# A change to a kernel

A Trainium2 kernel in Tile. Each change is traced through the code before it is run; then its result is given, and at the end why.

## The inputs

From the reference program:

~~~python
D_MODEL = 1024
BATCH = 1
SEQ = 256
DEPTH = 1
D_FF = 2816
EPS = 1e-6
N_HEADS_MLA = 16
QK_NOPE = 64
QK_ROPE = 32
QK_HEAD = QK_NOPE + QK_ROPE
V_HEAD = 64
Q_LORA = 384
KV_LORA = 256
ROPE_BASE = 10000.0
Q_BLOCK = 128
D_INNER = 2 * D_MODEL
SSM_HEAD_DIM = 64
SSM_HEADS = D_INNER // SSM_HEAD_DIM
SSM_GROUPS = 4
D_STATE = 128
CONV_WIDTH = 5
CHUNK = 128
XBC_DIM = D_INNER + 2 * SSM_GROUPS * D_STATE
IN_SPLITS = (Q_LORA, KV_LORA, QK_ROPE, D_INNER, XBC_DIM, SSM_HEADS, SSM_HEADS, D_MODEL, D_MODEL)
IN_DIM = sum(IN_SPLITS)
kernel_name = "hybrid_mla_bissd_macaron_block"
~~~

The reference program's inputs, by name, type and shape:

~~~text
x: float32 [1, 256, 1024]
positions: int32 [1, 256]
ffn1_norm: float32 [1, 1024]
ffn1_w_gate: float32 [1, 1024, 2816]
ffn1_w_up: float32 [1, 1024, 2816]
ffn1_w_down: float32 [1, 2816, 1024]
mix_norm: float32 [1, 1024]
w_in: float32 [1, 1024, 7904]
q_a_norm: float32 [1, 384]
w_q_b: float32 [1, 384, 1536]
kv_a_norm: float32 [1, 256]
w_kv_b: float32 [1, 256, 2048]
q_head_norm: float32 [1, 96]
k_head_norm: float32 [1, 96]
conv_w: float32 [1, 5, 1, 3072]
conv_b: float32 [1, 3072]
a_log_fwd: float32 [1, 32]
a_log_bwd: float32 [1, 32]
dt_bias_fwd: float32 [1, 32]
dt_bias_bwd: float32 [1, 32]
d_skip: float32 [1, 32]
ssm_norm: float32 [1, 2048]
w_attn_branch: float32 [1, 1024, 1024]
w_ssm_branch: float32 [1, 2048, 1024]
w_out: float32 [1, 1024, 1024]
ffn2_norm: float32 [1, 1024]
ffn2_w_gate: float32 [1, 1024, 2816]
ffn2_w_up: float32 [1, 1024, 2816]
ffn2_w_down: float32 [1, 2816, 1024]
~~~

## The kernel

This version passes the check below. Parts that the changes do not touch are left out, as marked.

~~~python
from contextlib import ExitStack
import numpy as np
import concourse.bass as bass
import concourse.tile as tile
from concourse import mybir
F32 = mybir.dt.float32
F32R = mybir.dt.float32r
I32 = mybir.dt.int32
AF = mybir.ActivationFunctionType
ALU = mybir.AluOpType
PSUM = bass.MemoryType.PSUM
P = 128
T = 256
DM = 1024
DFF = 2816
KD = DM // P
KF = DFF // P
EPS = 1e-6
RAWB, WB = 4, 4
NMM, NPL, NG = 3, 2, 3
EB, PRB, QKB = 4, 2, 2
PREF = (8, 10, 12, 14, 16, 18)
WPRI = 50
A0, DA = -0.0991, 0.1594
S0, DS, SF = 0.0193, 0.182, 0.896
F0, FS = 0.3821, 0.0646
NH = 16
HD = 96
NOPE = 64
ROPE = 32
HG = 2
NHG = NH // HG
G = 4
CW = 5
RHD = float(np.sqrt(HD))
PI = float(np.float32(np.pi))
V_F1, V_MIX, V_F2, V_QA, V_KVA, V_SSM, V_DSK, V_CW, V_CB = 0, 8, 16, 24, 27, 29, 45, 61, 181
V_N = 205
R_DTB, R_AL, R_GQ, R_GK, R_IF = 0, 64, 128, 224, 320
R_N = 336
C_ID, C_TF, C_TB, C_S1, C_S2 = 0, 128, 256, 384, 448
C_N = 480
def _parts(value, bits, n):
    out = []
    rest = value
    for _ in range(n - 1):
        e = np.floor(np.log2(abs(rest)))
        q = 2.0 ** (e - bits + 1)
        part = np.floor(rest / q) * q
        out.append(float(part))
        rest -= part
    out.append(float(np.float32(rest)))
    return out
def build(ctx, tc, A, out, dbg=None):
    nc = tc.nc
    V, S, TE = nc.vector, nc.scalar, nc.tensor
    dbg = dbg or {}
    def pool(name, bufs=1, **kw):
        return tc.tile_pool(name=name, bufs=bufs, **kw)
    cp = ctx.enter_context(pool("const"))
    rawp = ctx.enter_context(pool("raw", RAWB))
    wp = ctx.enter_context(pool("w", WB))
# ... lines 63 to 65 left out
    def dump(name, ap):
        if name in dbg:
            nc.sync.dma_start(dbg[name], ap)
    def copy(dst, src, scale=1.0):
        S.activation(dst, src, AF.Copy, scale=scale)
    def tt(dst, a, b, op):
        V.tensor_tensor(out=dst, in0=a, in1=b, op=op)
    def stt(dst, a, s, b, op0, op1):
        V.scalar_tensor_tensor(out=dst, in0=a, scalar=s, in1=b, op0=op0, op1=op1)
    def ts(dst, a, s1, s2, op0, op1=None):
        if op1 is None:
            V.tensor_scalar(out=dst, in0=a, scalar1=s1, scalar2=None, op0=op0)
        else:
            V.tensor_scalar(out=dst, in0=a, scalar1=s1, scalar2=s2, op0=op0, op1=op1)
    class Piece:
        def __init__(self, hi, lo):
            self.hi, self.lo = hi, lo
    def wload(src, sizes, pri=WPRI, pl=None, pool_lo=()):
        o = 0
        res = []
        for i, s in enumerate(sizes):
            raw = rawp.tile([P, 1088], F32, tag="raw", name="raw")
            nc.sync.dma_start(raw[:, :s], src[:, o:o + s])
            hi = (pl or wp).tile([P, 1024 if pl else 1088], F32R, tag="whi", name="whi")
            lo = (pl or wp).tile([P, 1024 if pl else 1088], F32R, tag="wlo", name="wlo")
            with tc.high_priority(pri):
                copy(hi[:, :s], raw[:, :s])
                if i in pool_lo:
                    nc.gpsimd.tensor_tensor(out=lo[:, :s], in0=raw[:, :s], in1=hi[:, :s], op=ALU.subtract)
                else:
                    tt(lo[:, :s], raw[:, :s], hi[:, :s], ALU.subtract)
            res.append(Piece(hi, lo))
            o += s
        return res
    def split(hi, lo, src, scale=None):
        if scale is None:
            copy(hi, src)
            tt(lo, src, hi, ALU.subtract)
        else:
            copy(hi, src, scale)
            stt(lo, src, scale, hi, ALU.mult, ALU.subtract)
    def wstat(ps, pieces, xs, k0, first, last):
        ks = [(pc, j) for pc, j0, n in pieces for j in range(j0, j0 + n)]
        for i, (pc, j) in enumerate(ks):
            w = slice(j * P, (j + 1) * P)
            xh, xl = xs[:, k0 + i, 0], xs[:, k0 + i, 1]
            TE.matmul(ps, pc.hi[:, w], xh, start=first and i == 0, stop=False)
            TE.matmul(ps, pc.hi[:, w], xl, start=False, stop=False)
            TE.matmul(ps, pc.lo[:, w], xh, start=False, stop=last and i == len(ks) - 1)
    def wstat2(ps, pieces, xs, k0, first, last):
        ks = [(pc, j) for pc, j0, n in pieces for j in range(j0, j0 + n)]
        for i, (pc, j) in enumerate(ks):
            w = slice(j * P, (j + 1) * P)
            a, b = first and i == 0, last and i == len(ks) - 1
            if not a:
                TE.matmul(ps[:, 0], pc.lo[:, w], xs[:, k0 + i, 0], start=False, stop=False)
            TE.matmul(ps, pc.hi[:, w], xs[:, k0 + i], start=a, stop=b)
            if a:
                TE.matmul(ps[:, 0], pc.lo[:, w], xs[:, k0 + i, 0], start=False, stop=False)
    def rsqrt(y, v, n):
        t = sm.tile([P, 8], I32, tag="rs_t", name="rs_t")[:, :n]
        a = sm.tile([P, 8], F32, tag="rs_a", name="rs_a")[:, :n]
        w = sm.tile([P, 8], F32, tag="rs_w", name="rs_w")[:, :n]
        ts(t, v.bitcast(I32), 1, None, ALU.logical_shift_right)
        ts(y.bitcast(I32), t, -1.0, float(0x5F3759DF), ALU.mult, ALU.add)
        ts(w, v, -0.5, None, ALU.mult)
        for _ in range(3):
            tt(a, y, y, ALU.mult)
            tt(a, a, w, ALU.mult)
            stt(y, a, 1.5, y, ALU.add, ALU.mult)
    vec = cp.tile([P, V_N], F32, name="vec")
    row = cp.tile([P, R_N], F32, name="row")
    cst = cp.tile([P, C_N], F32, name="cst")
    x = xp.tile([P, KD, T], F32, name="x")
    nc.scalar.dma_start(vec, A["vec"])
    nc.sync.dma_start(x[:, 0:2], A["xt"][:, 0:2])
    nc.scalar.dma_start(x[:, 2:4], A["xt"][:, 2:4])
    nc.scalar.dma_start(x[:, 4:8], A["xt"][:, 4:8])
    ident = cst[:, C_ID:C_ID + P]
    triF = cst[:, C_TF:C_TF + P]
    triB = cst[:, C_TB:C_TB + P]
    ones = cp.tile([P, P], F32, name="ones")
    V.memset(ones, 1.0)
    halfpi = cp.tile([P, 1], F32, name="halfpi")
    V.memset(halfpi, PI / 2)
    def token_sums(psp, sq, tag):
        ps = psp.tile([P, 512], F32, tag=tag, name="ps_sum")
        for t in range(2):
            TE.matmul(ps[:, t:t + 1], sq[:, t * P:(t + 1) * P], ones[:, 0:1], start=True, stop=True)
        return ps[:, 0:2]
    def token_rows(psp, r, tag):
        dg = sm.tile([P, 2, P], F32, tag="diag", name="diag", bufs=1)
        for t in range(2):
            ts(dg[:, t], ident, r[:, t:t + 1], None, ALU.mult)
        ps = psp.tile([P, 512], F32, tag=tag, name="ps_rows")
        TE.matmul(ps[:, :T], ones, dg.rearrange("p a b -> p (a b)"), start=True, stop=True)
        return ps[:, :T]
    def norm_rows(psp, sq, n, tag):
        v = sm.tile([P, 2], F32, tag="nv", name="nv")
        r = sm.tile([P, 2], F32, tag="nr", name="nr")
        ts(v, token_sums(psp, sq, tag), 1.0 / n, EPS, ALU.mult, ALU.add)
        rsqrt(r, v, 2)
        return token_rows(psp, r, tag)
    def xn_tiles():
        return xnp.tile([P, KD, 2, T], F32R, tag="xs", name="xs")
    class Norm:
        def __init__(self, vcol):
            self.xs = xn_tiles()
            self.vcol = vcol
            self.acc = sm.tile([P, T], F32, tag="nacc", name="nacc", bufs=1)
            self.n = 0
        def add(self, k):
            self.scale(k)
            self.square(k)
        def scale(self, k):
            g = vec[:, self.vcol + k:self.vcol + k + 1]
            split(self.xs[:, k, 0], self.xs[:, k, 1], x[:, k], g)
        def square(self, k):
            if self.n == 0:
                S.activation(self.acc, x[:, k], AF.Square)
            else:
                sq = sm.tile([P, T], F32, tag="nsq", name="nsq", bufs=1)
                S.activation(sq, x[:, k], AF.Square)
                tt(self.acc, self.acc, sq, ALU.add)
            self.n += 1
        def finish(self, psp, tag):
            R = sm.tile([P, T], F32, tag="R", name="R", bufs=1)
            copy(R, norm_rows(psp, self.acc, DM, tag))
            return R
    def ffn(norm, wgu, wd, after, hook=None):
        with ExitStack() as es:
            hp = es.enter_context(pool("h", reuse_waits="tile"))
            ev = es.enter_context(pool("ev", 3, reuse_waits="tile"))
            ps_mm = es.enter_context(pool("ps_f", 3, space=PSUM, reuse_waits="tile"))
            ps_r = es.enter_context(pool("ps_fr", 2, space=PSUM, reuse_waits="tile"))
            hs = hp.tile([P, KF, 2, T], F32R, name="hs")
            R = None
            for f in range(KF):
                ps = ps_mm.tile([P, 2, 2, T], F32, tag="mm", name="ps_gu")
# ... lines 205 to 217 left out
                if R is None:
                    R = norm.finish(ps_r, "r")
                gu = ev.tile([P, 2, T], F32, tag="gu", name="gu")
# ... lines 221 to 223 left out
                sg = ev.tile([P, T], F32, tag="sg", name="sg")
# ... lines 225 to 227 left out
            for d in range(KD):
                ps = ps_mm.tile([P, 2, 2, T], F32, tag="mm", name="ps_d")[:, 0]
                for c in range(2):
                    pcs = wload(wd[d, c], [768, 640])
                    wstat2(ps, [(pcs[0], 0, 6), (pcs[1], 0, 5)], hs, 11 * c, c == 0, c == 1)
                for i in range(2):
                    stt(x[:, d], ps[:, i], 0.5, x[:, d], ALU.mult, ALU.add)
                after(d)
    CCq = cp.tile([P, 2, ROPE], F32, name="CCq")
    SSq = cp.tile([P, 2, ROPE], F32, name="SSq")
    CCk = cp.tile([P, 2, ROPE], F32, name="CCk")
    SSk = cp.tile([P, 2, ROPE], F32, name="SSk")
    gqk = cp.tile([P, NOPE], F32, name="gqk")
    sel1 = cp.tile([P, 64], F32R, name="sel1")
    sel2 = cp.tile([P, 32], F32R, name="sel2")
    eye = cp.tile([P, P], F32R, name="eye")
    msk4 = cp.tile([P, 4, P], F32R, name="msk4")
    msk = (msk4[:, 2:4], msk4[:, 0:2], msk4[:, 1:3])
    aneg = cp.tile([P, 64], F32, name="aneg")
    def tables():
        H = ROPE // 2
        pos = sm.tile([P, 2], I32, tag="pos", name="pos", bufs=1)
        nc.sync.dma_start(pos, A["pos"])
        nc.sync.dma_start(row, A["row"])
        V.tensor_copy(sel1, cst[:, C_S1:C_S1 + 64])
        V.tensor_copy(sel2, cst[:, C_S2:C_S2 + 32])
        V.tensor_copy(eye, ident)
        ts(msk4[:, 0], ones, 1.0, 2.0 ** 100, ALU.subtract, ALU.mult)
        ts(msk4[:, 1], triB, 1.0, 2.0 ** 100, ALU.subtract, ALU.mult)
        ts(msk4[:, 2], triF, 1.0, 2.0 ** 100, ALU.subtract, ALU.mult)
        ts(msk4[:, 3], ones, 1.0, 2.0 ** 100, ALU.subtract, ALU.mult)
        posf = sm.tile([P, 2], F32, tag="posf", name="posf", bufs=1)
        V.tensor_copy(posf, pos)
        def tmp(name):
            return sm.tile([P, 2, H], F32, tag=name, name=name, bufs=1)
        r, n1, n2, s = tmp("rp_r"), tmp("rp_n1"), tmp("rp_n2"), tmp("rp_s")
        for t in range(2):
            ts(r[:, t], row[:, R_IF:R_IF + H], posf[:, t:t + 1], None, ALU.mult)
        MAGIC = 12582912.0
        big = _parts(2 * np.pi * 2.0 ** 14, 9, 6)
        one = _parts(2 * np.pi, 9, 4)
        ts(n1, r, 1.0 / (2 * np.pi * 2.0 ** 14), MAGIC, ALU.mult, ALU.add)
        ts(n1, n1, MAGIC, None, ALU.subtract)
        for c in big[:3]:
            stt(r, n1, -c, r, ALU.mult, ALU.add)
        ts(n2, r, 1.0 / (2 * np.pi), MAGIC, ALU.mult, ALU.add)
        ts(n2, n2, MAGIC, None, ALU.subtract)
        for c in one[:2]:
            stt(r, n2, -c, r, ALU.mult, ALU.add)
        for c in big[3:]:
            stt(r, n1, -c, r, ALU.mult, ALU.add)
        for c in one[2:]:
            stt(r, n2, -c, r, ALU.mult, ALU.add)
        ts(r, r, -3.1415925, 3.1415925, ALU.max, ALU.min)
        sin, cos = tmp("rp_sin"), tmp("rp_cos")
        S.activation(sin, r, AF.Sin)
        stt(s, r, -1.0, r, ALU.mult, ALU.max)
        S.activation(cos, s, AF.Sin, bias=halfpi, scale=-1.0)
        for CC, SS, g0, f in ((CCq, SSq, R_GQ + NOPE, 1.0), (CCk, SSk, R_GK + NOPE, RHD)):
            g1 = row[:, g0:g0 + H].unsqueeze(1).to_broadcast([P, 2, H])
            g2 = row[:, g0 + H:g0 + 2 * H].unsqueeze(1).to_broadcast([P, 2, H])
            stt(CC[:, :, 0:H], cos, f, g1, ALU.mult, ALU.mult)
            stt(CC[:, :, H:], cos, f, g2, ALU.mult, ALU.mult)
            stt(SS[:, :, 0:H], sin, -f, g2, ALU.mult, ALU.mult)
            stt(SS[:, :, H:], sin, f, g1, ALU.mult, ALU.mult)
        stt(gqk, row[:, R_GQ:R_GQ + NOPE], RHD, row[:, R_GK:R_GK + NOPE], ALU.mult, ALU.mult)
        dump("CCq", CCq)
        dump("SSq", SSq)
    n1 = Norm(V_F1)
    nm = Norm(V_MIX)
    pre_es = ctx.enter_context(ExitStack())
    first, pre = [], []
    def hook(f):
        if f == 0:
            nc.sync.dma_start(cst, A["cst"])
            for k in range(KD):
                n1.square(k)
        elif f == 3:
            tables()
        elif f in PREF:
            c, j = divmod(PREF.index(f), 2)
            if not first:
                pre.append(pre_es.enter_context(pool("pre", len(PREF), side="right")))
            first.extend(wload(A["w_in0"][c, :, 1024 * j:1024 * j + 1024], [1024], 0, pre[0]))
    ffn(n1, A["w_gu1"], A["w_d1"], lambda d: nm.add(d), hook)
    dump("x1", x)
    with ExitStack() as es:
        mp = es.enter_context(pool("mix", reuse_waits="tile"))
        m0_es = es.enter_context(ExitStack())
        m0 = m0_es.enter_context(pool("m0", reuse_waits="tile"))
        ps_mm = es.enter_context(pool("ps_mm", NMM, space=PSUM, reuse_waits="tile"))
        ps_pl = es.enter_context(pool("ps_pl", NPL, space=PSUM, reuse_waits="tile"))
        ps_g = es.enter_context(pool("ps_g", NG, space=PSUM, reuse_waits="tile"))
        def gbank(name):
            return ps_g.tile([P, 512], F32, tag="g", name=name)
        cqh = mp.tile([P, 3, T], F32R, name="cqh")
        cql = mp.tile([P, 3, T], F32R, name="cql")
        ckh = mp.tile([P, 2, T], F32R, name="ckh")
        ckl = mp.tile([P, 2, T], F32R, name="ckl")
        smt = m0.tile([P, 2, P], F32, name="smt")
        R = None
        craw = []
        for c in range(3):
            pcs, first = first[:2], first[2:]
            ps = ps_mm.tile([P, 2, T], F32, tag="mm", name="ps_in0")
            for j in range(2):
                wstat(ps[:, j], [(pcs[j], 0, KD)], nm.xs, 0, True, True)
            if R is None:
                R = nm.finish(ps_g, "g")
            cr = m0.tile([P, 2, T], F32, tag="cr", name="cr", bufs=3)
            tt(cr, ps, R.unsqueeze(1).to_broadcast([P, 2, T]), ALU.mult)
            craw += [cr[:, 0], cr[:, 1]]
        pre_es.close()
        ss = es.enter_context(pool("ssd", reuse_waits="tile", side="right"))
        xs = xn_tiles()
        for k in range(KD):
            xr = m0.tile([P, T], F32, tag="xr", name="xr", bufs=2)
            stt(xr, x[:, k], vec[:, V_MIX + k:V_MIX + k + 1], R, ALU.mult, ALU.mult)
            split(xs[:, k, 0], xs[:, k, 1], xr)
        def latent(src, hi, lo, vcol, n):
            acc = sm.tile([P, T], F32, tag="nacc", name="lacc", bufs=1)
            for i, s in enumerate(src):
                if i == 0:
                    S.activation(acc, s, AF.Square)
                else:
                    sq = sm.tile([P, T], F32, tag="nsq", name="lsq", bufs=1)
# ... lines 354 to 356 left out
            v = mp.tile([P, 2], F32, name=f"v_{vcol}", tag=f"v_{vcol}")
# ... lines 358 to 361 left out
        rk = mp.tile([P, 2], F32, name="rk")
        rsqrt(rk, vk, 2)
        hc = mp.tile([P, 2, 2], F32, name="hc")
# ... lines 365 to 370 left out
        H = ROPE // 2
        kr = mp.tile([P, 2, ROPE], F32, name="kr")
        krs = m0.tile([P, 2, ROPE], F32, name="krs")
        kss = mp.tile([P, 2], F32, name="kss")
        tt(krs, kpe, kpe, ALU.mult)
        V.tensor_reduce(out=kss, in_=krs, axis=mybir.AxisListType.X, op=ALU.add)
# ... lines 377 to 379 left out
        tt(kr, kr, krs, ALU.add)
        ts(hc[:, 1], kss, EPS * HD, None, ALU.add)
        u = m0.tile([P, 2, 64], F32, name="dt_u")
        e = m0.tile([P, 2, 64], F32, name="dt_e")
        dt = mp.tile([P, 2, 64], F32, name="dt")
        tt(u, smt[:, :, 0:64], row[:, R_DTB:R_DTB + 64].unsqueeze(1).to_broadcast([P, 2, 64]), ALU.add)
        stt(e, u, -1.0, u, ALU.mult, ALU.max)
        S.activation(e, e, AF.Exp, scale=-1.0)
        S.activation(aneg, row[:, R_AL:R_AL + 64], AF.Exp)
        q = m0.tile([P, 2, 64], F32, name="dt_q")
        ts(q, e, 2.0, None, ALU.add)
        V.reciprocal(out=q, in_=q)
        tt(e, e, q, ALU.mult)
        tt(q, e, e, ALU.mult)
        pl = m0.tile([P, 2, 64], F32, name="dt_p")
        ts(pl, q, 1.0 / 17.0, None, ALU.mult)
        for c in (15.0, 13.0, 11.0, 9.0, 7.0, 5.0, 3.0):
            stt(pl, pl, 1.0 / c, q, ALU.add, ALU.mult)
# ... lines 398 to 400 left out
        da = m0.tile([P, 2, 64], F32, name="da")
        stt(da, dt, -1.0, aneg.unsqueeze(1).to_broadcast([P, 2, 64]), ALU.mult, ALU.mult)
        dump("dt", dt)
        sgt = m0.tile([P, 2, P], F32, name="sgt")
        ts(sgt[:, 0], triF, 1.0, None, ALU.subtract)
        ts(sgt[:, 1], triB, 1.0, None, ALU.subtract)
        pa = gbank("ps_acs")
        for o, c, m in ((0, 0, sgt[:, 0]), (0, 1, triF), (32, 0, triB), (32, 1, sgt[:, 1])):
            TE.matmul(pa[:, c * 64 + o:c * 64 + o + 32], m, da[:, c, o:o + 32], start=True, stop=True)
        acs = mp.tile([P, 2, 64], F32, name="acs")
        V.tensor_copy(acs, pa[:, :P].rearrange("p (a b) -> p a b", a=2))
        nacs = mp.tile([P, 2, 64], F32, name="nacs")
        ts(nacs, acs, -1.0, None, ALU.mult)
        st1 = mp.tile([P, T], F32R, name="st1")
        st2 = mp.tile([P, T], F32R, name="st2")
        dup = m0.tile([P, 2, 2, P], F32, name="dup")
        for c in range(2):
            V.tensor_copy(dup[:, 0, c].rearrange("p (a b) -> p a b", a=2),
                          acs[:, c].unsqueeze(1).to_broadcast([P, 2, 64]))
            o = 32 * (1 - c)
            V.tensor_copy(dup[:, 1, c].rearrange("p (a b) -> p a b", a=4),
                          acs[:, c, o:o + 32].unsqueeze(1).to_broadcast([P, 4, 32]))
        pd = gbank("ps_dup")
        for i in range(2):
            for c in range(2):
                TE.transpose(pd[:, (2 * i + c) * P:(2 * i + c + 1) * P], dup[:, i, c], ident)
        copy(st1, pd[:, 0:T])
        tt(st1[64:128], pd[64:128, 0:T], st1[64:128], ALU.subtract)
        copy(st2, pd[:, T:2 * T])
        tt(st2[32:64], pd[32:64, T:2 * T], st2[32:64], ALU.subtract)
        dump("acs", acs)
        as_ = xn_tiles()
        ms = mp.tile([P, 8, 2, T], F32R, name="ms")
        mpb = mp.tile([P, 8, T], F32, name="mpb")
        m0_es.close()
        at_es = es.enter_context(ExitStack())
        at = at_es.enter_context(pool("attn", reuse_waits="tile"))
        def in_group(g):
            xz = []
            def pair(c):
                xc = ss.tile([P, 2, T], F32, tag="xz", name="xz", bufs=10)
                xz.append(xc)
                pcs = wload(A["w_in1"][g, c], [1024, 1024], pool_lo=(1,))
                ps = ps_mm.tile([P, 2, T], F32, tag="mm", name="ps_in1")
                for j in range(2):
                    wstat(ps[:, j], [(pcs[j], 0, KD)], xs, 0, True, True)
                for j in range(2 if c < 3 else 0):
                    i = 2 * c + j
                    ci = V_CW + (6 * g + i) * CW
                    cb = V_CB + 6 * g + i
                    S.activation(xc[:, j], ps[:, j], AF.Identity, bias=vec[:, cb:cb + 1],
                                 scale=vec[:, ci + 2:ci + 3])
                    for w in (0, 1, 3, 4):
                        s = w - 2
                        a0, a1 = max(0, -s), min(T, T - s)
                        stt(xc[:, j, a0:a1], ps[:, j, a0 + s:a1 + s], vec[:, ci + w:ci + w + 1],
                            xc[:, j, a0:a1], ALU.mult, ALU.add)
                if c >= 3:
                    last = S.activation(xc, ps, AF.Copy)
                if c == 4:
                    with tc.issue_after(last.ins), tc.high_priority():
                        for xc in xz:
                            S.activation(xc, xc, AF.Silu)
            return xz, [lambda c=c: pair(c) for c in range(5)]
        ends = [None, None]
        def attn_group(g):
            st = {}
            def proj():
                qs = at.tile([P, 2, HG * HD], F32, tag="qs", name="qs", bufs=1)
                kv = at.tile([P, 2, HG * P], F32, tag="kv", name="kv", bufs=2)
                (pw,) = wload(A["w_qkv"][g], [3 * HG * HD + 2 * HG * P])
                ko = 3 * HG * HD
                for t in range(2):
                    tk = slice(t * P, (t + 1) * P)
                    ps = gbank("ps_qkv")
                    pq, pk = ps[:, :HG * HD], ps[:, 256:256 + HG * P]
                    for k in range(3):
                        w = slice(k * HG * HD, (k + 1) * HG * HD)
                        TE.matmul(pq, cqh[:, k, tk], pw.hi[:, w], start=k == 0, stop=False)
                        TE.matmul(pq, cqh[:, k, tk], pw.lo[:, w], start=False, stop=False)
                        TE.matmul(pq, cql[:, k, tk], pw.hi[:, w], start=False, stop=k == 2)
                    for k in range(2):
                        w = slice(ko + k * HG * P, ko + (k + 1) * HG * P)
                        TE.matmul(pk, ckh[:, k, tk], pw.hi[:, w], start=k == 0, stop=False)
                        TE.matmul(pk, ckh[:, k, tk], pw.lo[:, w], start=False, stop=False)
                        TE.matmul(pk, ckl[:, k, tk], pw.hi[:, w], start=False, stop=k == 1)
                    copy(qs[:, t], pq)
                    copy(kv[:, t], pk, rk[:, t:t + 1])
                sq = at.tile([P, 512], F32, tag="pr", name="sq", bufs=PRB)[:, :2 * HG * HD].rearrange("p (t h d) -> p t h d", t=2, h=HG)
                v = at.tile([P, 2, 2, HG], F32, tag="hv", name="hv", bufs=2)
                r = at.tile([P, 2, 2, HG], F32, tag="hr", name="hr", bufs=2)
                q4 = qs.rearrange("p t (h d) -> p t h d", h=HG)
                k4 = kv[:, :, 0:HG * NOPE].rearrange("p t (h d) -> p t h d", h=HG)
                S.activation(sq, q4, AF.Square)
                V.tensor_reduce(out=v[:, 0], in_=sq, axis=mybir.AxisListType.X, op=ALU.add)
                S.activation(sq[:, :, :, :NOPE], k4, AF.Square)
                V.tensor_reduce(out=v[:, 1], in_=sq[:, :, :, :NOPE], axis=mybir.AxisListType.X, op=ALU.add)
                tt(v, v, hc.unsqueeze(3).to_broadcast([P, 2, 2, HG]), ALU.add)
                rsqrt(r.rearrange("p a b c -> p (a b c)"), v.rearrange("p a b c -> p (a b c)"), 4 * HG)
                qr = q4[:, :, :, NOPE:]
                m2 = at.tile([P, 2, HG, ROPE], F32, tag="m2", name="m2", bufs=1)
                b = [P, 2, HG, H]
                tt(m2[:, :, :, 0:H], qr[:, :, :, H:], SSq[:, :, 0:H].unsqueeze(2).to_broadcast(b), ALU.mult)
                tt(m2[:, :, :, H:], qr[:, :, :, 0:H], SSq[:, :, H:].unsqueeze(2).to_broadcast(b), ALU.mult)
                tt(qr, qr, CCq.unsqueeze(2).to_broadcast([P, 2, HG, ROPE]), ALU.mult)
                tt(qr, qr, m2, ALU.add)
                ka = at.tile([P, 2, HG, HD], F32, tag="ka", name="ka", bufs=1)
                kn = ka[:, :, :, :NOPE].rearrange("p t h d -> p (t h) d")
                tt(ka[:, :, :, :NOPE], k4, r[:, 1].unsqueeze(3).to_broadcast([P, 2, HG, NOPE]), ALU.mult)
                tt(kn, kn, gqk.unsqueeze(1).to_broadcast([P, 2 * HG, NOPE]), ALU.mult)
                tt(ka[:, :, :, NOPE:], kr.unsqueeze(2).to_broadcast([P, 2, HG, ROPE]),
                   r[:, 1].unsqueeze(3).to_broadcast([P, 2, HG, ROPE]), ALU.mult)
                rs = r[:, 0]
                st.update(qs=qs, kv=kv, ka=ka, rs=rs)
            def head(h):
# ... lines 516 to 520 left out
                qk = at.tile([P, 512], F32, tag="qk", name="qk", bufs=QKB)
# ... lines 522 to 526 left out
                mx = at.tile([P, 2], F32, tag="mx", name="mx", bufs=2)
# ... lines 528 to 530 left out
                pr = at.tile([P, 512], F32, tag="pr", name="pr", bufs=PRB).rearrange("p (a b) -> p a b", a=2)
                sm_ = at.tile([P, 2], F32, tag="sme", name="sme", bufs=2)
# ... lines 533 to 543 left out
                pT = at.tile([P, 2, T], F32, tag="pT", name="pT", bufs=2)
                copy(pT, pp.rearrange("p (a b) -> p a b", a=2))
                st[h] = pT
                if h % 2:
                    po = gbank("ps_o")
                    for kt in range(2):
                        for j in range(2):
                            hh_ = h - 1 + j
                            TE.matmul(po[64 * j:64 * j + 64, :T],
                                      kv[:, kt, HG * NOPE + hh_ * 64:HG * NOPE + (hh_ + 1) * 64],
                                      st[hh_][:, kt], start=kt == 0, stop=kt == 1)
                    i = g * HG // 2 + h // 2
                    split(as_[:, i, 0], as_[:, i, 1], po[:, :T])
            return [proj] + [lambda h=h: head(h) for h in range(HG)]
        def ssd_group(g, xz):
            st = {}
            def start():
                BT, CT = xz[0][:, 0], xz[0][:, 1]
                pc = gbank("ps_cb")
                for c in range(2):
                    TE.matmul(pc[:, c * T:(c + 1) * T], BT[:, c * P:(c + 1) * P], CT, start=True, stop=True)
                cb = ss.tile([P, 4, P], F32, tag="cb", name="cb", bufs=1)
                copy(cb, pc.rearrange("p (a b) -> p a b", a=4))
                cb = (cb[:, 0:2], cb[:, 2:4], cb[:, 0:4:3])
                st["cb"] = cb
                for c in range(2):
                    px = gbank("ps_xT")
                    for i in range(4):
                        TE.transpose(px[:, i * P:(i + 1) * P], xz[1 + i // 2][:, i % 2, c * P:(c + 1) * P], ident)
                    for d in range(2):
                        xd = ss.tile([P, 8, 64], F32, tag="xd", name="xd", bufs=4)
                        o = 32 * d + 8 * g
                        tt(xd, px.rearrange("p (h d) -> p h d", h=8),
                           dt[:, c, o:o + 8].unsqueeze(2).to_broadcast([P, 8, 64]), ALU.mult)
                        st[c, d] = xd
                st["y"] = ss.tile([P, 4, T], F32, tag="yg", name="yg", bufs=1)
            def pair(p):
                cb = st["cb"]
                M = []
                for i in range(3):
                    pp = ps_pl.tile([P, 2, T], F32, tag="pl", name="ps_pl")
                    E = ss.tile([P, 2, T], F32, tag="E", name="E", bufs=EB)
                    for j in range(2):
                        h = 8 * g + 2 * p + j
                        lh = sel1[:, 32 * i + h:32 * i + h + 1] if i < 2 else sel2[:, h:h + 1]
                        TE.matmul(pp[:, j], eye, msk[i], start=True, stop=False)
                        TE.matmul(pp[:, j], lh.to_broadcast([P, P]), st1 if i < 2 else st2, start=False, stop=True)
                    for j in range(2):
                        h = 8 * g + 2 * p + j
                        if i < 2:
                            o = 32 * i + h
                            ends[1] = S.activation(E[:, j], pp[:, j], AF.Exp, bias=nacs[:, i, o:o + 1])
                        else:
                            S.activation(E[:, j, 0:P], pp[:, j, 0:P], AF.Exp, bias=nacs[:, 0, 32 + h:33 + h])
                            ends[1] = S.activation(E[:, j, P:T], pp[:, j, P:T], AF.Exp, bias=nacs[:, 1, h:h + 1])
                    E4 = E.rearrange("p j (a b) -> p j a b", a=2)
                    tt(E4, E4, cb[i].unsqueeze(1).to_broadcast([P, 2, 2, P]), ALU.mult)
                    M.append(E)
                py = gbank("ps_y")
                plan = ((0, 0, 0, 0, T), (1, 1, 1, 0, T), (0, 1, 2, 0, P), (1, 0, 2, P, T))
                for n, (c, d, i, a, b) in enumerate(plan):
                    for j in range(2):
                        hh_ = 2 * p + j
                        TE.matmul(py[64 * j:64 * j + 64, a:b], st[c, d][:, hh_], M[i][:, j, a:b],
                                  start=n == 0, stop=n == 3)
                y = st["y"][:, p]
                dc = V_DSK + 4 * g + p
                stt(y, xz[1 + p // 2][:, p % 2], vec[:, dc:dc + 1], py[:, :T], ALU.mult, ALU.add)
                tt(y, y, xz[3 + p // 2][:, p % 2], ALU.mult)
            def finish():
                y = st["y"]
                sq = [ss.tile([P, 2, T], F32, tag="E", name="ysq", bufs=EB) for _ in range(2)]
                for i in range(2):
                    S.activation(sq[i], y[:, 2 * i:2 * i + 2], AF.Square)
                tt(sq[0], sq[0], sq[1], ALU.add)
                tt(sq[0][:, 0], sq[0][:, 0], sq[0][:, 1], ALU.add)
                pr = norm_rows(ps_g, sq[0][:, 0], 512.0, "g")
                for i in range(4):
                    sc = V_SSM + 4 * g + i
                    stt(y[:, i], y[:, i], vec[:, sc:sc + 1], pr, ALU.mult, ALU.mult)
                o = 4 * (g % 2)
                split(ms[:, o:o + 4, 0], ms[:, o:o + 4, 1], y)
                dump(f"m{g}", y)
            return [start] + [lambda p=p: pair(p) for p in range(4)] + [finish]
        def branch(b, c):
            pcs = wload(A["w_sb"][b, c], [1024, 1024], pool_lo=(1,))
            if b == 0:
                return halves(mpb[:, 2 * c:2 * c + 2], pcs, ms)
            ps = ps_mm.tile([P, 2, T], F32, tag="mm", name="ps_sb")
            for j in range(2):
                wstat(ps[:, j], [(pcs[j], 0, 8)], ms, 0, True, True)
            d = mpb[:, 2 * c:2 * c + 2]
            tt(d, d, ps, ALU.add)
        def halves(dst, pcs, xs):
            for j in range(2):
                ps = ps_mm.tile([P, 2, T], F32, tag="mm", name="ps_half")
                wstat2(ps, [(pcs[j], 0, 8)], xs, 0, True, True)
                copy(dst[:, j], ps[:, 1])
                tt(dst[:, j], ps[:, 0], dst[:, j], ALU.add)
        xz, units = in_group(0)
        for u_ in units:
            u_()
        gt = [None] * 8
        def gates(c):
            gt[c] = ss.tile([P, 2, T], F32, tag="xz", name="gt", bufs=10)
            pcs = wload(A["w_in2"][c], [1024, 1024], pool_lo=(1,))
            halves(gt[c], pcs, xs)
        plan = []
        def put(key, unit):
            plan.append((key, len(plan), unit))
        heads = [u_ for g in range(NHG) for u_ in attn_group(g)]
        for i, u_ in enumerate(heads):
            put(A0 + DA * i, u_)
        for g in range(G):
            for i, u_ in enumerate(ssd_group(g, xz)):
                put(g + (S0 + DS * i if i < 5 else SF), u_)
            if g + 1 < G:
                xz, fill = in_group(g + 1)
                if g == 2:
                    fill = fill + [lambda c=c: branch(0, c) for c in range(4)]
            else:
                fill = [lambda c=c: gates(c) for c in range(8)]
            for i, u_ in enumerate(fill):
                put(g + F0 + FS * i / len(fill), u_)
        for _, _, u_ in sorted(plan, key=lambda z: z[:2]):
            u_()
        with tc.issue_after(ends[0].ins), tc.issue_after(ends[1].ins):
            for c in range(8):
                S.activation(gt[c], gt[c], AF.Sigmoid)
        for c in range(4):
            pcs = wload(A["w_ab"][c], [1024, 1024])
            ps = ps_mm.tile([P, 2, T], F32, tag="mm", name="ps_ab")
# ... lines 676 to 688 left out
        for c in range(4):
            pcs = wload(A["w_o"][c], [1024, 1024])
            ps = ps_mm.tile([P, 2, T], F32, tag="mm", name="ps_o2")
# ... lines 692 to 698 left out
def _tiles(w):
    k, m = w.shape
    return w.reshape(k // P, P, m // P, P).transpose(2, 1, 0, 3)
def _pairs(t):
    n, p, k, m = t.shape
    return np.ascontiguousarray(t.reshape(n // 2, 2, p, k, m).transpose(0, 2, 1, 3, 4)).reshape(n // 2, p, 2 * k * m)
def _cols(v):
    return np.asarray(v).reshape(-1, P).T
# ... lines 707 to 720 left out
def prepare(inputs):
    I = {k: np.asarray(v) for k, v in inputs.items()}
    w = {k: v[0] for k, v in I.items() if k not in ("x", "positions")}
    B = {}
# ... lines 725 to 749 left out
    B["w_in2"] = _pairs(_tiles(win[:, ogt:ogt + 2 * DM]))
# ... lines 751 to 755 left out
    B["w_sb"] = np.stack([_pairs(_tiles(sb[:1024])), _pairs(_tiles(sb[1024:]))])
# ... lines 757 to 768 left out
def kernel(**inputs):
    import concourse.bacc as bacc
    from concourse.bass_utils import run_bass_kernel_spmd
    B = prepare(inputs)
    nc = bacc.Bacc("TRN2", target_bir_lowering=False, num_devices=1)
    A = {k: nc.dram_tensor(f"in_{k}", a.shape, mybir.dt.from_np(a.dtype), kind="ExternalInput").ap()
         for k, a in B.items()}
    o = nc.dram_tensor("out_0", (P, KD, T), F32, kind="ExternalOutput").ap()
# ... lines 777 to 783 left out
~~~

## The check

Each version is built for the chip and then run in the instruction-level simulator with its race detector on. The run must end, and the outputs must be finite and agree with the reference within bounds. A version can fail by a data race, a semaphore race, a deadlock, NaN or inf, wrong values, a read of memory that it has not written, or a refusal by the build. The simulator fills memory that was never written with NaN and refuses most reads of bytes that still belong to an earlier tile. Tile gives a tile its slot at its first write; tiles of one tag take their slots in the order in which the code first writes them, while other ready work may be reordered; a deadlock over slots is found when the kernel is built.

## Change 1, to the kernel above

~~~diff
--- before.py
+++ after.py
@@ -17,12 +17,14 @@
 KF = DFF // P
 EPS = 1e-6
 RAWB, WB = 4, 4
-NMM, NPL, NG = 3, 2, 3
-EB, PRB, QKB = 4, 2, 2
+NMM, NG = 3, 5
+EB, RB, PRB, QKB = 3, 4, 2, 2
 PREF = (8, 10, 12, 14, 16, 18)
 WPRI = 50
 A0, DA = -0.0991, 0.1594
 S0, DS, SF = 0.0193, 0.182, 0.896
+PLO = (1,)
+LA, LC = 0.182, 0.05
 F0, FS = 0.3821, 0.0646
 NH = 16
 HD = 96
@@ -84,10 +86,10 @@
         o = 0
         res = []
         for i, s in enumerate(sizes):
-            raw = rawp.tile([P, 1088], F32, tag="raw", name="raw")
+            raw = rawp.tile([P, 1024], F32, tag="raw", name="raw")
             nc.sync.dma_start(raw[:, :s], src[:, o:o + s])
-            hi = (pl or wp).tile([P, 1024 if pl else 1088], F32R, tag="whi", name="whi")
-            lo = (pl or wp).tile([P, 1024 if pl else 1088], F32R, tag="wlo", name="wlo")
+            hi = (pl or wp).tile([P, 1024], F32R, tag="whi", name="whi")
+            lo = (pl or wp).tile([P, 1024], F32R, tag="wlo", name="wlo")
             with tc.high_priority(pri):
                 copy(hi[:, :s], raw[:, :s])
                 if i in pool_lo:
@@ -135,7 +137,7 @@
             stt(y, a, 1.5, y, ALU.add, ALU.mult)
     vec = cp.tile([P, V_N], F32, name="vec")
     row = cp.tile([P, R_N], F32, name="row")
-    cst = cp.tile([P, C_N], F32, name="cst")
+    cst = cp.tile([P, C_S1], F32, name="cst")
     x = xp.tile([P, KD, T], F32, name="x")
     nc.scalar.dma_start(vec, A["vec"])
     nc.sync.dma_start(x[:, 0:2], A["xt"][:, 0:2])
@@ -238,24 +240,13 @@
     CCk = cp.tile([P, 2, ROPE], F32, name="CCk")
     SSk = cp.tile([P, 2, ROPE], F32, name="SSk")
     gqk = cp.tile([P, NOPE], F32, name="gqk")
-    sel1 = cp.tile([P, 64], F32R, name="sel1")
-    sel2 = cp.tile([P, 32], F32R, name="sel2")
-    eye = cp.tile([P, P], F32R, name="eye")
-    msk4 = cp.tile([P, 4, P], F32R, name="msk4")
-    msk = (msk4[:, 2:4], msk4[:, 0:2], msk4[:, 1:3])
+    scr = tc.dram_tile([32, 2, T], F32, name="scr")
     aneg = cp.tile([P, 64], F32, name="aneg")
     def tables():
         H = ROPE // 2
         pos = sm.tile([P, 2], I32, tag="pos", name="pos", bufs=1)
         nc.sync.dma_start(pos, A["pos"])
         nc.sync.dma_start(row, A["row"])
-        V.tensor_copy(sel1, cst[:, C_S1:C_S1 + 64])
-        V.tensor_copy(sel2, cst[:, C_S2:C_S2 + 32])
-        V.tensor_copy(eye, ident)
-        ts(msk4[:, 0], ones, 1.0, 2.0 ** 100, ALU.subtract, ALU.mult)
-        ts(msk4[:, 1], triB, 1.0, 2.0 ** 100, ALU.subtract, ALU.mult)
-        ts(msk4[:, 2], triF, 1.0, 2.0 ** 100, ALU.subtract, ALU.mult)
-        ts(msk4[:, 3], ones, 1.0, 2.0 ** 100, ALU.subtract, ALU.mult)
         posf = sm.tile([P, 2], F32, tag="posf", name="posf", bufs=1)
         V.tensor_copy(posf, pos)
         def tmp(name):
@@ -299,7 +290,7 @@
     first, pre = [], []
     def hook(f):
         if f == 0:
-            nc.sync.dma_start(cst, A["cst"])
+            nc.sync.dma_start(cst, A["cst"][:, :C_S1])
             for k in range(KD):
                 n1.square(k)
         elif f == 3:
@@ -316,7 +307,6 @@
         m0_es = es.enter_context(ExitStack())
         m0 = m0_es.enter_context(pool("m0", reuse_waits="tile"))
         ps_mm = es.enter_context(pool("ps_mm", NMM, space=PSUM, reuse_waits="tile"))
-        ps_pl = es.enter_context(pool("ps_pl", NPL, space=PSUM, reuse_waits="tile"))
         ps_g = es.enter_context(pool("ps_g", NG, space=PSUM, reuse_waits="tile"))
         def gbank(name):
             return ps_g.tile([P, 512], F32, tag="g", name=name)
@@ -381,7 +371,7 @@
         ts(hc[:, 1], kss, EPS * HD, None, ALU.add)
         u = m0.tile([P, 2, 64], F32, name="dt_u")
         e = m0.tile([P, 2, 64], F32, name="dt_e")
-        dt = mp.tile([P, 2, 64], F32, name="dt")
+        dt = m0.tile([P, 2, 64], F32, name="dt")
         tt(u, smt[:, :, 0:64], row[:, R_DTB:R_DTB + 64].unsqueeze(1).to_broadcast([P, 2, 64]), ALU.add)
         stt(e, u, -1.0, u, ALU.mult, ALU.max)
         S.activation(e, e, AF.Exp, scale=-1.0)
@@ -409,25 +399,22 @@
             TE.matmul(pa[:, c * 64 + o:c * 64 + o + 32], m, da[:, c, o:o + 32], start=True, stop=True)
         acs = mp.tile([P, 2, 64], F32, name="acs")
         V.tensor_copy(acs, pa[:, :P].rearrange("p (a b) -> p a b", a=2))
-        nacs = mp.tile([P, 2, 64], F32, name="nacs")
-        ts(nacs, acs, -1.0, None, ALU.mult)
-        st1 = mp.tile([P, T], F32R, name="st1")
-        st2 = mp.tile([P, T], F32R, name="st2")
-        dup = m0.tile([P, 2, 2, P], F32, name="dup")
+        dup = m0.tile([P, 2, 2, 64], F32, name="dup")
+        V.tensor_copy(dup, acs.unsqueeze(2).to_broadcast([P, 2, 2, 64]))
+        pd = gbank("ps_dup")
         for c in range(2):
-            V.tensor_copy(dup[:, 0, c].rearrange("p (a b) -> p a b", a=2),
-                          acs[:, c].unsqueeze(1).to_broadcast([P, 2, 64]))
-            o = 32 * (1 - c)
-            V.tensor_copy(dup[:, 1, c].rearrange("p (a b) -> p a b", a=4),
-                          acs[:, c, o:o + 32].unsqueeze(1).to_broadcast([P, 4, 32]))
-        pd = gbank("ps_dup")
-        for i in range(2):
-            for c in range(2):
-                TE.transpose(pd[:, (2 * i + c) * P:(2 * i + c + 1) * P], dup[:, i, c], ident)
-        copy(st1, pd[:, 0:T])
-        tt(st1[64:128], pd[64:128, 0:T], st1[64:128], ALU.subtract)
-        copy(st2, pd[:, T:2 * T])
-        tt(st2[32:64], pd[32:64, T:2 * T], st2[32:64], ALU.subtract)
+            TE.transpose(pd[:, c * P:(c + 1) * P], dup[:, c].rearrange("p a b -> p (a b)"), ident)
+        acsT = m0.tile([P, T], F32, name="acsT")
+        copy(acsT[0:64], pd[0:64, 0:T])
+        for d in range(2):
+            nc.scalar.dma_start(scr[:, d], acsT[32 * d:32 * d + 32])
+        nl = mp.tile([P, 2, 64], F32, name="nl")
+        ts(u, dt, 2.0 ** -120, None, ALU.max)
+        S.activation(nl, u, AF.Ln)
+        S.activation(e, nl, AF.Exp, scale=-1.0)
+        tt(e, e, u, ALU.mult)
+        stt(nl, e, -1.0, nl, ALU.add, ALU.add)
+        tt(nl, nl, acs, ALU.subtract)
         dump("acs", acs)
         as_ = xn_tiles()
         ms = mp.tile([P, 8, 2, T], F32R, name="ms")
@@ -435,12 +422,13 @@
         m0_es.close()
         at_es = es.enter_context(ExitStack())
         at = at_es.enter_context(pool("attn", reuse_waits="tile"))
+        silu = {}
         def in_group(g):
             xz = []
             def pair(c):
                 xc = ss.tile([P, 2, T], F32, tag="xz", name="xz", bufs=10)
                 xz.append(xc)
-                pcs = wload(A["w_in1"][g, c], [1024, 1024], pool_lo=(1,))
+                pcs = wload(A["w_in1"][g, c], [1024, 1024], pool_lo=PLO)
                 ps = ps_mm.tile([P, 2, T], F32, tag="mm", name="ps_in1")
                 for j in range(2):
                     wstat(ps[:, j], [(pcs[j], 0, KD)], xs, 0, True, True)
@@ -460,7 +448,7 @@
                 if c == 4:
                     with tc.issue_after(last.ins), tc.high_priority():
                         for xc in xz:
-                            S.activation(xc, xc, AF.Silu)
+                            silu[g] = S.activation(xc, xc, AF.Silu)
             return xz, [lambda c=c: pair(c) for c in range(5)]
         ends = [None, None]
         def attn_group(g):
@@ -468,8 +456,7 @@
             def proj():
                 qs = at.tile([P, 2, HG * HD], F32, tag="qs", name="qs", bufs=1)
                 kv = at.tile([P, 2, HG * P], F32, tag="kv", name="kv", bufs=2)
-                (pw,) = wload(A["w_qkv"][g], [3 * HG * HD + 2 * HG * P])
-                ko = 3 * HG * HD
+                pw, pv = wload(A["w_qkv"][g], [3 * HG * HD, 2 * HG * P])
                 for t in range(2):
                     tk = slice(t * P, (t + 1) * P)
                     ps = gbank("ps_qkv")
@@ -480,10 +467,10 @@
                         TE.matmul(pq, cqh[:, k, tk], pw.lo[:, w], start=False, stop=False)
                         TE.matmul(pq, cql[:, k, tk], pw.hi[:, w], start=False, stop=k == 2)
                     for k in range(2):
-                        w = slice(ko + k * HG * P, ko + (k + 1) * HG * P)
-                        TE.matmul(pk, ckh[:, k, tk], pw.hi[:, w], start=k == 0, stop=False)
-                        TE.matmul(pk, ckh[:, k, tk], pw.lo[:, w], start=False, stop=False)
-                        TE.matmul(pk, ckl[:, k, tk], pw.hi[:, w], start=False, stop=k == 1)
+                        w = slice(k * HG * P, (k + 1) * HG * P)
+                        TE.matmul(pk, ckh[:, k, tk], pv.hi[:, w], start=k == 0, stop=False)
+                        TE.matmul(pk, ckh[:, k, tk], pv.lo[:, w], start=False, stop=False)
+                        TE.matmul(pk, ckl[:, k, tk], pv.hi[:, w], start=False, stop=k == 1)
                     copy(qs[:, t], pq)
                     copy(kv[:, t], pk, rk[:, t:t + 1])
                 sq = at.tile([P, 512], F32, tag="pr", name="sq", bufs=PRB)[:, :2 * HG * HD].rearrange("p (t h d) -> p t h d", t=2, h=HG)
@@ -562,71 +549,72 @@
                 pc = gbank("ps_cb")
                 for c in range(2):
                     TE.matmul(pc[:, c * T:(c + 1) * T], BT[:, c * P:(c + 1) * P], CT, start=True, stop=True)
-                cb = ss.tile([P, 4, P], F32, tag="cb", name="cb", bufs=1)
-                copy(cb, pc.rearrange("p (a b) -> p a b", a=4))
-                cb = (cb[:, 0:2], cb[:, 2:4], cb[:, 0:4:3])
-                st["cb"] = cb
+                cb = ss.tile([P, 6, P], F32, tag="cb", name="cb", bufs=1)
+                pc4 = pc.rearrange("p (a b) -> p a b", a=4)
+                copy(cb[:, 1:3], pc4[:, 1:3])
+                for i, j, m in ((0, 0, triF), (3, 3, triB), (4, 0, triB), (5, 3, triF)):
+                    tt(cb[:, i], pc4[:, j], m, ALU.mult)
+                st["cb"] = cb.rearrange("p a b -> p (a b)")
                 for c in range(2):
                     px = gbank("ps_xT")
                     for i in range(4):
                         TE.transpose(px[:, i * P:(i + 1) * P], xz[1 + i // 2][:, i % 2, c * P:(c + 1) * P], ident)
-                    for d in range(2):
-                        xd = ss.tile([P, 8, 64], F32, tag="xd", name="xd", bufs=4)
-                        o = 32 * d + 8 * g
-                        tt(xd, px.rearrange("p (h d) -> p h d", h=8),
-                           dt[:, c, o:o + 8].unsqueeze(2).to_broadcast([P, 8, 64]), ALU.mult)
-                        st[c, d] = xd
+                    st[c] = ss.tile([P, 8, 64], F32, tag="xt", name="xt", bufs=4)
+                    copy(st[c], px.rearrange("p (h d) -> p h d", h=8))
                 st["y"] = ss.tile([P, 4, T], F32, tag="yg", name="yg", bufs=1)
+            def decays(p):
+                for h in range(8 * g + 2 * p, 8 * g + 2 * p + 2):
+                    row_ = ss.tile([P, 2 * T], F32, tag="rows", name="rows", bufs=RB)
+                    nc.gpsimd.dma_start(row_, scr[h].rearrange("a b -> (a b)").unsqueeze(0).to_broadcast([P, 2 * T]))
+                    st["row", h] = row_
+            def weights(p):
+                cb = st["cb"]
+                for h in range(8 * g + 2 * p, 8 * g + 2 * p + 2):
+                    E = ss.tile([P, 3 * T], F32, tag="E", name="E", bufs=EB)
+                    row_ = st["row", h]
+                    with tc.issue_after(silu[g].ins):
+                        for a, n, b, c, w in ((0, T, 0, 0, h), (T, T, T, 1, 32 + h),
+                                              (2 * T, P, T, 0, 32 + h), (2 * T + P, P, P, 1, h)):
+                            ends[1] = S.activation(E[:, a:a + n], row_[:, b:b + n], AF.Exp, bias=nl[:, c, w:w + 1])
+                    stt(E, E, 3e38, cb, ALU.min, ALU.mult)
+                    E6 = E.rearrange("p (a b) -> p a b", a=6)
+                    tt(E6[:, 0:4:3], E6[:, 0:4:3], E6[:, 4:6], ALU.add)
+                    st["E", h] = E
             def pair(p):
-                cb = st["cb"]
-                M = []
-                for i in range(3):
-                    pp = ps_pl.tile([P, 2, T], F32, tag="pl", name="ps_pl")
-                    E = ss.tile([P, 2, T], F32, tag="E", name="E", bufs=EB)
+                M = [st["E", 8 * g + 2 * p + j] for j in range(2)]
+                py = gbank("ps_y")
+                for c in range(2):
                     for j in range(2):
-                        h = 8 * g + 2 * p + j
-                        lh = sel1[:, 32 * i + h:32 * i + h + 1] if i < 2 else sel2[:, h:h + 1]
-                        TE.matmul(pp[:, j], eye, msk[i], start=True, stop=False)
-                        TE.matmul(pp[:, j], lh.to_broadcast([P, P]), st1 if i < 2 else st2, start=False, stop=True)
-                    for j in range(2):
-                        h = 8 * g + 2 * p + j
-                        if i < 2:
-                            o = 32 * i + h
-                            ends[1] = S.activation(E[:, j], pp[:, j], AF.Exp, bias=nacs[:, i, o:o + 1])
-                        else:
-                            S.activation(E[:, j, 0:P], pp[:, j, 0:P], AF.Exp, bias=nacs[:, 0, 32 + h:33 + h])
-                            ends[1] = S.activation(E[:, j, P:T], pp[:, j, P:T], AF.Exp, bias=nacs[:, 1, h:h + 1])
-                    E4 = E.rearrange("p j (a b) -> p j a b", a=2)
-                    tt(E4, E4, cb[i].unsqueeze(1).to_broadcast([P, 2, 2, P]), ALU.mult)
-                    M.append(E)
-                py = gbank("ps_y")
-                plan = ((0, 0, 0, 0, T), (1, 1, 1, 0, T), (0, 1, 2, 0, P), (1, 0, 2, P, T))
-                for n, (c, d, i, a, b) in enumerate(plan):
-                    for j in range(2):
-                        hh_ = 2 * p + j
-                        TE.matmul(py[64 * j:64 * j + 64, a:b], st[c, d][:, hh_], M[i][:, j, a:b],
-                                  start=n == 0, stop=n == 3)
+                        TE.matmul(py[64 * j:64 * j + 64, :T], st[c][:, 2 * p + j], M[j][:, c * T:(c + 1) * T],
+                                  start=c == 0, stop=c == 1)
                 y = st["y"][:, p]
                 dc = V_DSK + 4 * g + p
                 stt(y, xz[1 + p // 2][:, p % 2], vec[:, dc:dc + 1], py[:, :T], ALU.mult, ALU.add)
                 tt(y, y, xz[3 + p // 2][:, p % 2], ALU.mult)
             def finish():
                 y = st["y"]
-                sq = [ss.tile([P, 2, T], F32, tag="E", name="ysq", bufs=EB) for _ in range(2)]
+                sq = [ss.tile([P, 3 * T], F32, tag="E", name="ysq", bufs=EB)[:, 0:2 * T] for _ in range(2)]
                 for i in range(2):
-                    S.activation(sq[i], y[:, 2 * i:2 * i + 2], AF.Square)
+                    S.activation(sq[i], y[:, 2 * i:2 * i + 2].rearrange("p a b -> p (a b)"), AF.Square)
                 tt(sq[0], sq[0], sq[1], ALU.add)
-                tt(sq[0][:, 0], sq[0][:, 0], sq[0][:, 1], ALU.add)
-                pr = norm_rows(ps_g, sq[0][:, 0], 512.0, "g")
+                tt(sq[0][:, 0:T], sq[0][:, 0:T], sq[0][:, T:], ALU.add)
+                pr = norm_rows(ps_g, sq[0][:, 0:T], 512.0, "g")
                 for i in range(4):
                     sc = V_SSM + 4 * g + i
                     stt(y[:, i], y[:, i], vec[:, sc:sc + 1], pr, ALU.mult, ALU.mult)
                 o = 4 * (g % 2)
                 split(ms[:, o:o + 4, 0], ms[:, o:o + 4, 1], y)
                 dump(f"m{g}", y)
-            return [start] + [lambda p=p: pair(p) for p in range(4)] + [finish]
+            def at(i):
+                return g + S0 + DS * i
+            put(at(0), start)
+            for p in range(4):
+                put(at(1 + p) - LA, lambda p=p: decays(p))
+                put(at(1 + p), lambda p=p: weights(p))
+                put(at(1 + p) + LC, lambda p=p: pair(p))
+            put(g + SF, finish)
         def branch(b, c):
-            pcs = wload(A["w_sb"][b, c], [1024, 1024], pool_lo=(1,))
+            pcs = wload(A["w_sb"][b, c], [1024, 1024], pool_lo=PLO)
             if b == 0:
                 return halves(mpb[:, 2 * c:2 * c + 2], pcs, ms)
             ps = ps_mm.tile([P, 2, T], F32, tag="mm", name="ps_sb")
@@ -646,7 +634,7 @@
         gt = [None] * 8
         def gates(c):
             gt[c] = ss.tile([P, 2, T], F32, tag="xz", name="gt", bufs=10)
-            pcs = wload(A["w_in2"][c], [1024, 1024], pool_lo=(1,))
+            pcs = wload(A["w_in2"][c], [1024, 1024], pool_lo=PLO)
             halves(gt[c], pcs, xs)
         plan = []
         def put(key, unit):
@@ -655,8 +643,7 @@
         for i, u_ in enumerate(heads):
             put(A0 + DA * i, u_)
         for g in range(G):
-            for i, u_ in enumerate(ssd_group(g, xz)):
-                put(g + (S0 + DS * i if i < 5 else SF), u_)
+            ssd_group(g, xz)
             if g + 1 < G:
                 xz, fill = in_group(g + 1)
                 if g == 2:
~~~

### Trace

1. Hunks in order.
- Constants: `NG` 3→5, `NPL` gone, `EB` 4→3, new `RB=4`, `PLO`, `LA`, `LC`.
- `wload`: tags raw, whi, wlo become 1024 columns wide.
- `cst` shrinks to 384 columns, and its DMA is sliced to match.
- `sel1`, `sel2`, `eye`, `msk4` and their writes are removed; DRAM tile `scr` [32,2,256] is added.
- Pool `ps_pl` is removed; `dt` moves to `m0`.
- `nacs`, `st1`, `st2` are replaced by `acsT`, two DMAs into `scr`, and `nl` (Ln, Exp).
- `silu[g]` records the last Silu of each group.
- `proj`: weights come in two pieces, 576 and 512.
- `start`: `cb` has 6 blocks, four of them masked; tag xd becomes xt, without dt.
- New units `decays` (tag rows, GpSimd DMA from `scr`) and `weights` (tag E, [P,768]); `pair` has four matmuls.
- `finish` uses slices of tag E; `ssd_group` calls `put` itself.

2. Space and widths. PSUM in the mixer: mm 3 × one 2 KiB bank plus g 5 banks is 8, the total that 3+2+3 gave. Printed `wload` sizes are 768, 640, 1024, 576, 512, all ≤1024; the gate/up load in `ffn` is left out. SBUF per partition: E 8→9 KiB, rows +8 KiB, cb +1 KiB; raw/whi/wlo −3 KiB, constants −3.25 KiB, `mp` −2.5 KiB net. Net growth is about 1 KiB. The total cannot be formed. `proj`: `pw` and `pv` hold two of four slots per tag; `pv` slices are 0:256 and 256:512.

3. `scr`: who writes it first? `dup[:, c]` is acs[:, c] twice, [128,128]. After the transpose, `pd[w, c*128+tok] = acs[tok, c, w]` for w<64. `scr[h, d] = acsT[32d+h]`, all 32×2×256 written. Thus `row_[0:256]` is forward head h and `row_[256:512]` backward. The read is a Tile-tracked DMA after a DMA on a `dram_tile`. The Trainium skill, DMA: Bandwidth & Descriptors, says a DMA source may repeat as a broadcast, and that a dependent DMA needs the first one's completion wait. Tile generates that from the tile's accesses. No cast is involved.

4. Does `dt` outlive `m0`? Its readers are `da`, `dump` and `ts(u, dt, 2.0 ** -120, ...)`, all above `m0_es.close()`. `nl = ln u + (u·exp(−ln u) − 1) − acs` is finite for finite dt. `nl` sits in `mp`.

5. Plan order, g=0. `start` is at 0.0193. `decays(0)` is at 0.0193+0.182−0.182, equal up to rounding, and it reads only `scr`, so either order is valid. `weights` keys: 0.2013, 0.3833, 0.5653, 0.7473; `pair` keys: 0.2513, 0.4333, 0.6153, 0.7973; `finish` 0.896. `silu[0]` is set before the plan runs. `silu[g+1]` is set by the fill unit c=4 at key ≤ g+0.4467, before `weights(0)` of group g+1 at g+1.2013. The local `at` shadows the attention pool only inside `ssd_group`, which does not use that pool.

6. Slots. Tag E, 3 slots: `weights(0)` takes two, `pair(0)` frees them, `weights(1)` takes the third and then one freed by `pair(0)`, whose matmuls need only these two tiles, xt and a g bank. `finish` takes two after `pair(3)`. Tag rows, 4 slots: at most `decays(p)` and `decays(p+1)` are live; if `decays(p+2)` sorts before `weights(p+1)`, the slots of p are already free in program order. Tag xt: two per group in four slots. No cycle appears here.

7. `cb`. `pc4` blocks: 0 = (src c0, tok c0), 1 = (c0, c1), 2 = (c1, c0), 3 = (c1, c1). All six blocks of `cb` are written: 1 and 2 by `copy`, the others by `tt`. ScalarE and VectorE both read the bank of `pc`; Tile serialises same-bank pairs of two engines within a tensor. Each `tt` has one PSUM input.

8. Layout of E. Block 0,1: forward row, bias c0. Blocks 2,3: backward row, bias c1. Block 4: backward row tok c0, bias c0, mask triB. Block 5: `row_[128:256]`, forward tok c1, bias c1, mask triF. `E6[:, 0:4:3] += E6[:, 4:6]` folds both directions on the diagonals. This covers the four terms of the old `plan`. In `pair`, the two groups use partitions 0–63 and 64–127, different quadrants, so both `start=True` are independent.

9. The removed block: what did `msk` do? The old exponent was `eye·msk + row` plus the bias `nacs`, with −2^100 on masked positions, so Exp gave 0 there and never saw a positive argument. The new Exp takes `row_ + nl` with no mask: `S.activation(E[:, a:a + n], row_[:, b:b + n], AF.Exp, bias=nl[:, c, w:w + 1])`. Block 5: `acs[:,1,0:32]` is triF·da, a running sum of negative da. For source j after token l the exponent is acs[l] − acs[j] + ln dt[j], the sum of dt·A over l<t≤j, positive. For l=0, j=127 it sums 127 terms. Blocks 0, 3 and 4 behave alike on their masked triangles.

10. Does it overflow? fp32 exp overflows above about 88.7. With ln dt of a few units negative, that needs a mean dt·exp(A_log) near 0.7 in one of 64 head-directions. The input draws are not printed. The code itself expects it: the next line is `stt(E, E, 3e38, cb, ALU.min, ALU.mult)`, a clamp just under the fp32 maximum, useful only against inf. With dt a softplus of a projection of normalised x plus a bias, and A above 1, the sum over 127 tokens plausibly passes 88.

11. Following the inf. The activation writes +inf into E. `min(inf, 3e38) = 3e38`, times `cb`, where `cb = pc4·mask` is ±0 on the masked triangle, gives 0. That assumes triF/triB are 0/1 with the orientation the old `(tri − 1)·2^100` used; block 0 pairs with triF, block 3 with triB, block 4 with triB and block 5 with triF, which match `msk[0]`, `msk[1]` and the old `cb[:, 0:4:3]` with `msk[2]`. Unmasked exponents are ≤ ln dt. The final output is therefore finite and right in value, but E holds inf between the Exp and the clamp, and the clamp reads it. The Trainium skill does not say whether a transient inf is tolerated; the failure kinds count inf that turns up on the way.

12. Weighing. Slots, banks, shapes, `scr` ordering and the block mapping close. Accuracy of folding ln dt into the exponent is a small risk for F, and SBUF growth a small risk for H. The one open fault is the unmasked Exp of step 9, which does not depend on schedule and is met in the `weights` unit of any head that overflows. It is uncertain on two counts: the input magnitudes, and whether the inf is flagged before the clamp removes it. The forecast is inf on the way, with a pass the close alternative.

Verdict before the run: it produces NaN or inf (chance of passing: 42 in 100).

### Result

The version produced NaN or inf.

~~~text
NonfiniteError: dt.float32@rows_2879_set:[[512, 128], [1, 256]]_acted has 7914 nonfinite elements, 24.151611328125%
~~~

## Trying a fix

Step 9 found this fault and steps 10 and 11 followed its inf. The message's `[[512, 128], [1, 256]]` is one 256-column read of `row_`. Its 7914 nonfinite elements fit the 8128-element masked triangle. Exponents must be bounded before `Exp`; the `3e38` clamp comes later.

~~~diff
--- before.py
+++ after.py
@@ -573,9 +573,10 @@
                     E = ss.tile([P, 3 * T], F32, tag="E", name="E", bufs=EB)
                     row_ = st["row", h]
+                    for a, n, b, c, w in ((0, T, 0, 0, h), (T, T, T, 1, 32 + h),
+                                          (2 * T, P, T, 0, 32 + h), (2 * T + P, P, P, 1, h)):
+                        ts(E[:, a:a + n], row_[:, b:b + n], nl[:, c, w:w + 1], 80.0, ALU.add, ALU.min)
                     with tc.issue_after(silu[g].ins):
-                        for a, n, b, c, w in ((0, T, 0, 0, h), (T, T, T, 1, 32 + h),
-                                              (2 * T, P, T, 0, 32 + h), (2 * T + P, P, P, 1, h)):
-                            ends[1] = S.activation(E[:, a:a + n], row_[:, b:b + n], AF.Exp, bias=nl[:, c, w:w + 1])
-                    stt(E, E, 3e38, cb, ALU.min, ALU.mult)
+                        ends[1] = S.activation(E, E, AF.Exp)
+                    tt(E, E, cb, ALU.mult)
                     E6 = E.rearrange("p (a b) -> p a b", a=6)
                     tt(E6[:, 0:4:3], E6[:, 0:4:3], E6[:, 4:6], ALU.add)
~~~

The four `ts` calls write all 768 columns of `E`, bounded by 80, so `Exp` stays below about 5.6e34 and the zeros in `cb` remove the masked part. Unmasked exponents are at most about ln dt and keep their values. No tile or byte is added. The remaining risks are the mixed pointer and immediate scalars, the rounding of `nl` beside large `acs`, and a race or space fault that the first message hid. Chance of passing: 77 in 100.

The patched version passed the check.

The run confirms that bounding the sum of `row_` and `nl` at 80 before `Exp` removes the nonfinite result, with mixed pointer and immediate scalars accepted and values within bounds. It cures the fault; the program was not run on a chip. The try named a space fault as one that the first message might hide, but the first version had already been built and was running when it stopped, and the patch adds no bytes. It gives up the bias fused into the activation: four VectorE `ts` calls now form the argument. The run does not isolate swapping the `3e38` clamp for `tt`, nor show how much error the rounding of `nl` adds.

## Why change 1 failed

The rule comes from the message: a nonfinite activation result stops the run, even where a later instruction would remove it. Before the change, `msk` added −2^100 in PSUM ahead of `Exp`, so masked positions gave 0.

By the code, min(inf, 3e38) times a zero mask gives 0, so likely only the checker objects. The Trainium skill, ScalarE activation tables: per-element evaluation and per-set limits, says that an argument at or above a function's high threshold selects its high saturation cubic; the kernel was not run on a chip to see what exp gives there.

The trace in hindsight. Steps 9 and 11 decided it, and both hold. Step 10 was a guess, since the input draws are not printed; the result settles that the overflow occurs. Step 12's other doubt is settled too: the inf is flagged at the activation, before the clamp. The failing instruction is 256 wide, so the overflow was met in block 0 or block 3, not the block 5 that step 9 worked through. Step 2 rested on the left-out `ffn` loads and step 11 on the unprinted `triF`/`triB`. The build fitted in SBUF. The `nl` lines stand unchanged in the patched version, so folding in ln dt stayed within the bounds.

To carry over. When a change moves a triangular mask from before an Exp to a multiply after it, work out the exponent's sign and size on the masked entries. The simulator stops at the activation's inf, so an argument that can overflow must be masked or bounded before the Exp; clamping the result after it is too late for the check.
